# A change to a kernel

A Trainium2 kernel in raw Bass. Each change is traced through the code before it is run; then its result is given, and at the end why.

## The inputs

From the reference program:

~~~python
D_MODEL = 1024
BATCH = 1
SEQ = 256
DEPTH = 2
DEC_BATCH = 8
DEC_SEQ = 8
PAST_LEN = 2048
PAGE_SIZE = 128
N_RET_HEADS = 4
RET_DK = D_MODEL // N_RET_HEADS
RET_DV = 2 * RET_DK
RET_QK = N_RET_HEADS * RET_DK
RET_V = N_RET_HEADS * RET_DV
RET_CHUNK = 128
ROPE_BASE = 10000.0
D_CONV = D_MODEL
CONV_WIDTH = 31
D_FF = ((8 * D_MODEL // 3 + 255) // 256) * 256
N_IN = 2 * RET_QK + 2 * RET_V + 2 * D_CONV + 2 * D_MODEL
EPS = 1e-6
kernel_name = "retnet_conformer_gated_hybrid_step"
_drawn_inputs = setup_inputs
def setup_inputs(seed: int = 0) -> dict:
    key = jax.random.key(seed)
    ks = jax.random.split(key, 24)
    f32 = jnp.float32
    def nrm(k, shape, scale):
        return jax.random.normal(k, shape, f32) * scale
    def gain(k, shape):
        return 1.0 + 0.02 * jax.random.normal(k, shape, f32)
    return {
        "x_prompt": nrm(ks[0], (BATCH, SEQ, D_MODEL), 1.0),
        "x_sample": nrm(ks[1], (DEC_BATCH, DEC_SEQ, D_MODEL), 1.0),
        "state_ret": nrm(ks[2], (DEPTH, DEC_BATCH, N_RET_HEADS, RET_DK, RET_DV), 0.5),
        "state_conv": nrm(ks[3], (DEPTH, DEC_BATCH, CONV_WIDTH - 1, D_CONV), 0.5),
        "g_mix_pre": gain(ks[4], (DEPTH, D_MODEL)),
        "g_mix_post": gain(ks[5], (DEPTH, D_MODEL)),
        "g_ffn_pre": gain(ks[6], (DEPTH, D_MODEL)),
        "g_ffn_post": gain(ks[7], (DEPTH, D_MODEL)),
        "w_in": nrm(ks[8], (DEPTH, D_MODEL, N_IN), D_MODEL ** -0.5),
        "b_gate": nrm(ks[9], (DEPTH, 2 * D_MODEL), 0.02),
        "ret_gn_gain": gain(ks[10], (DEPTH, RET_V)),
        "w_ret_out": nrm(ks[11], (DEPTH, RET_V, D_MODEL), RET_V ** -0.5),
        "conv_w": nrm(ks[12], (DEPTH, CONV_WIDTH, D_CONV), CONV_WIDTH ** -0.5),
        "conv_b": nrm(ks[13], (DEPTH, D_CONV), 0.02),
        "conv_ln_g": gain(ks[14], (DEPTH, D_CONV)),
        "conv_ln_b": nrm(ks[15], (DEPTH, D_CONV), 0.02),
        "w_conv_out": nrm(ks[16], (DEPTH, D_CONV, D_MODEL), D_CONV ** -0.5),
        "w_o": nrm(ks[17], (DEPTH, D_MODEL, D_MODEL), D_MODEL ** -0.5),
        "w_ffn_gate": nrm(ks[18], (DEPTH, D_MODEL, D_FF), D_MODEL ** -0.5),
        "w_ffn_up": nrm(ks[19], (DEPTH, D_MODEL, D_FF), D_MODEL ** -0.5),
        "w_ffn_down": nrm(ks[20], (DEPTH, D_FF, D_MODEL), D_FF ** -0.5),
    }
def setup_inputs(seed=0):
    import zlib
    import numpy as np
    out = dict(_drawn_inputs(seed))
    spreads = {}
    factors = {'g_ffn_post': 3.184,
     'b_gate': 5.913,
     'ret_gn_gain': 3.303,
     'conv_ln_g': 2.692,
     'conv_ln_b': 3.048}
    for name, (base, spread) in spreads.items():
        noise = np.random.default_rng([zlib.crc32(name.encode()), seed]).standard_normal(out[name].shape)
        drawn = base * np.exp(spread * noise) if base else spread * noise
        out[name] = __import__('jax').numpy.asarray(drawn.astype(out[name].dtype))
    for name, factor in factors.items():
        out[name] = (out[name] * factor).astype(out[name].dtype)
    return out
~~~

## The kernel

This version passes the check below. Parts that the changes do not touch are left out, as marked.

~~~python
# ... lines 1 to 3 stand in the diff
import concourse.bass as bass
from concourse import mybir
F32 = mybir.dt.float32
F32R = mybir.dt.float32r
ALU = mybir.AluOpType
ACT = mybir.ActivationFunctionType
ds = bass.ds
P = 128
D = 1024
DEPTH = 2
SEQ = 256
DB, DS = 8, 8
PAST = 2048
T = SEQ + DB * DS
HEADS = 4
DK, DV = 256, 512
TAPS = 31
PAD = TAPS - 1
FF = 2816
EPS = 1e-6
KT = D // P
FT = FF // P
VT = HEADS * DV // P
# ... lines 27 to 33 left out
SQS, SQ_RET, SQ_CONV, SQ_POST, SQ_FFN, SQ_POST2 = 44, 8, 12, 20, 28, 36
STATS, ST_X, ST_CMEAN, ST_CVAR, ST_POST, ST_FFN, ST_POST2 = 10, 1, 5, 6, 7, 8, 9
# ... lines 36 to 42 stand in the diff
BEFORE = {0: 27, 1: 25, 2: 26}
# ... lines 44 to 50 stand in the diff
    with ctx:
        def sem(name):
            return ctx.enter_context(nc.semaphore(name))
        at = [-(-nc.sbuf_base // 32) * 32]
        def sb(name, *shape, dtype=F32, offset=None):
            where = at[0] if offset is None else offset
            if offset is None:
                at[0] += -(-4 * math.prod(shape) // 32) * 32
            return nc.alloc_sbuf_tensor_at(name, [P, *shape], dtype, offset=where)
# ... lines 60 to 64 left out
        acc = sb("acc", KT, T)
# ... lines 66 to 71 left out
        par = sb("par", NPAR)
        ones_d = sb("ones_d", P)
        ones_v = sb("ones_v", P)
        eps = sb("eps", 1)
        qkv_at = at[0]
        qkv = sb("qkv", 8, T)
        sgb = sb("sgb", KT, T, offset=qkv_at)
        sq8 = sb("sq8", KT, T, offset=qkv_at)
        go_at = at[0]
        go = sb("go", VT, T)
        zhi = sb("zhi", KT, T, dtype=F32R, offset=go_at)
        zlo = sb("zlo", KT, T, dtype=F32R, offset=go_at + KT * T * 4)
# ... lines 84 to 93 stand in the diff
        vtok = sb("vtok", 3, DV)
        vshi, vslo = sb("vshi", DV, dtype=F32R), sb("vslo", DV, dtype=F32R)
        stm = sb("stm", MASKW)
# ... lines 97 to 104 stand in the diff
        vdup = sb("vdup", 4, P, offset=sqo_at + 8 * P)
        kd = sb("kd", DK, offset=sqo_at + 24 * P)
# ... lines 107 to 116 stand in the diff
        w_ready = [sem(f"w_ready{i}") for i in range(RING)]
        hi_done = sem("hi_done")
# ... lines 119 to 121 left out
        stat_done = sem("stat_done")
# ... lines 123 to 136 left out
        head_sum, conv_sum = sem("head_sum"), sem("conv_sum")
        g_hi, g_ready = sem("g_hi"), sem("g_ready")
        z_hi, z_ready = sem("z_hi"), sem("z_ready")
        m_hi, m_ready = sem("m_hi"), sem("m_ready")
# ... lines 141 to 147 left out
        conv_step, sample_conv_step = sem("conv_step"), sem("sample_conv_step")
# ... lines 149 to 152 left out
        post_step = sem("post_step")
        ffn_step = sem("ffn_step")
# ... lines 155 to 160 stand in the diff
        x_stored = sem("x_stored")
        def col(c0, n):
            return con[:, c0:c0 + n]
        def g_(c):
            return par[:, c:c + 1]
        block = ctx.enter_context(nc.Block())
        @block.sync
        def _(sp):
# ... lines 169 to 171 left out
            with sp.Fori(1, DEPTH * UNITS // RING + 1) as i:
# ... lines 173 to 175 left out
            for s in range(RING):
                sp.wait_ge(w_ready[s], (DEPTH * UNITS // RING + 1) * 16)
        @block.gpsimd
# ... lines 179 to 194 stand in the diff
                    s = b % RING
                    pool.dma_start(rs_out[(l * HEADS + hd) * DB + b], state[s][:, :, :]).then_inc(r_stored[s], 16)
                    if b == DB - 1:
                        pool.wait_ge(act_aux, (l * HEADS + hd) * AUX_ACT + 5)
                        pool.wait_ge(stat_read, l * STATS + (hd + (ST_X + 1)))
                        pool.tensor_tensor(sqo[:, 0:2, :], oT[:, 0:2, :], oT[:, 2:4, :], ALU.add).then_inc(head_sum, 1)
                        pool.wait_ge(head_sum, (l * HEADS + hd) * 4 + 1)
                        pool.tensor_tensor(sqo[:, 0, :], sqo[:, 0, :], sqo[:, 1, :], ALU.add).then_inc(head_sum, 1)
                    if b and not (last and b > RING):
                        pool.wait_ge(r_stored[(b - 1) % RING], (l * HEADS + hd) * 32 + 16 * ((b - 1) // RING + 1))
                        load(l, hd * DB + (b - 1 + RING), (b - 1) % RING)
                if not last:
                    pool.wait_ge(r_stored[RING - 1], (l * HEADS + hd) * 32 + 32)
                    load(l, hd * DB + (DB - 1 + RING), RING - 1)
                pool.wait_ge(act_aux, (l * HEADS + hd) * AUX_ACT + 7)
                pool.dma_start(rp_out[l * HEADS + hd], pst[:, :, :]).then_inc(pst_stored, 16)
                pool.wait_ge(sq_done, l * SQS + (hd + (SQ_RET + 1)))
# ... lines 212 to 251 stand in the diff
            for n in range(0, KT, 2):
                pool.wait_ge(post_step, (DEPTH - 1) * POSTS + (8 + n + 2))
                pool.dma_start(x_out[:, n:n + 2, :], x[:, n:n + 2, :]).then_inc(x_stored, 16)
            pool.wait_ge(x_stored, KT // 2 * 16)
            pool.wait_ge(par_loaded, (DEPTH + 1) * 16)
            pool.wait_ge(pst_stored, DEPTH * HEADS * 16)
        @block.tensor
        def _(pe):
# ... lines 260 to 309 left out
            def early(l, hd, j, first=False):
                H = l * HEADS + hd
                ident = con[:, C_ID:C_ID + P]
                def value_rows(c):
                    for e in range(4):
                        src = qkv[:, 4 + e, c * P:(c + 1) * P] if c < 2 else vdup[:, e, :]
# ... lines 316 to 364 left out
            def late_state(l, hd, b, d, half):
# ... lines 366 to 375 left out
                if b == DB - 1 and d == 1 and half == 1:
                    mm.then_inc(stat_done, 1)
# ... lines 378 to 416 left out
            def head(l, hd, first):
                H = l * HEADS + hd
                for j in range(HEAD_UNITS):
# ... lines 420 to 432 left out
                    unit(l, hd * 3 + (U_HEAD // RING + j // RING), j % RING, j % 4, h_tile,
                         between=None if first else lambda k: late(l, hd - 1, j, k))
                    early(l, hd, j, first)
# ... lines 436 to 438 left out
            with pe.Fori(0, DEPTH) as l:
                stat(l, 0, lambda k: sq8[:, k, :], KT, ones_d, lambda k: pe.wait_ge(sq_done, l * SQS + (k + 1))).then_inc(stat_done, 1)
# ... lines 441 to 443 left out
                with pe.Fori(1, 4) as i:
                    for j in range(4):
# ... lines 446 to 448 left out
                            pe.wait_ge(u_ready, l * 16 + i * 4 + (j - 3))
# ... lines 450 to 456 stand in the diff
                        pe.wait_ge(sg_ready, l * 16 + (13 + n))
# ... lines 458 to 461 left out
                for n in range(KT):
# ... lines 463 to 473 left out
                    for p in range(2):
                        u = U_RET + 3 * n + 1 + p
# ... lines 476 to 488 stand in the diff
                        if n % 2 == 0:
# ... lines 490 to 498 left out
                for n in range(KT):
# ... lines 500 to 504 left out
                    unit(l, u // RING, u % RING, n % 4, h_tile,
                         ready=(lambda k: pe.wait_ge(m_ready, l * 8 + (k + 1))) if n == 0 else None,
                         between=(lambda k: square_mean(l, SQ_POST, n - 1) if k == 4 else None) if n else None)
                square_mean(l, SQ_POST, KT - 1).then_inc(stat_done, 1)
                keep_clock(20)
                pe.wait_ge(stat_read, l * STATS + (ST_POST + 1))
                stat(l, 0, lambda k: sq8[:, k, :], KT, ones_d,
                     lambda k: pe.wait_ge(sq_done, l * SQS + (SQ_FFN + k + 1))).then_inc(stat_done, 1)
# ... lines 513 to 515 left out
                with pe.Fori(1, FT // 2) as i:
                    for j in range(4):
                        pe.wait_ge(ffn_step, l * (2 * FT) + i * 4 + (j - 3))
                        unit(l, i + U_GU // RING, j, j, h_tile)
                pe.wait_ge(stat_read, l * STATS + (ST_FFN + 1))
                for n in range(KT):
                    if n < 4:
                        pe.wait_ge(ffn_step, l * (2 * FT) + (2 * FT - 3 + n))
                    else:
                        pe.wait_ge(y_copied, l * 16 + (8 + n - 3))
                    for p in range(3):
                        u = U_DOWN + 3 * n + p
                        unit(l, u // RING, u % RING, n % 4, tile_of(fhi, flo), k0=8 * p, n=min(8, FT - 8 * p),
                             start=(p == 0), stop=(p == 2),
                             ready=(lambda k: pe.wait_ge(f_ready, l * FT + (k + 1))) if n == 0 else None,
                             between=(lambda k: square_mean(l, SQ_POST2, n - 1) if k == 4 else None) if n and p == 0 else None)
                square_mean(l, SQ_POST2, KT - 1).then_inc(stat_done, 1)
                keep_clock(20)
        @block.scalar
        def _(act):
# ... lines 536 to 564 left out
            def sigmoid(dst, src, bias=None):
                if bias is None:
                    act.activation(dst, src, ACT.Sigmoid).then_inc(sig_done, 1)
                else:
                    act.activation(dst, src, ACT.Sigmoid, bias=bias).then_inc(sig_done, 1)
            def late(l, hd, j):
# ... lines 571 to 576 left out
                if j == 5:
                    act.wait_ge(stat_done, l * STATS + (hd + (ST_X + 1)))
                    act.activation(oT[:, :, SEQ:T], X[:, 0:256].rearrange("p (e t) -> p e t", e=4), ACT.Copy).then_inc(stat_read, 1)
# ... lines 580 to 589 left out
            def head(l, hd, first):
                H = l * HEADS + hd
                for j in range(HEAD_UNITS):
# ... lines 593 to 604 left out
                    if j == 8:
                        act.wait_ge(rope_step, H * ROPES + ROPES)
                        act.wait_ge(v_copied, H * 4 + 4)
                        for buf, t0, n in ((kdup, 2, 2), (vdup, 4, 4)):
                            src = qkv[:, t0:t0 + n, SEQ:T].rearrange("p d (o t) -> p d o t", o=1).to_broadcast([P, n, 2, T - SEQ])
                            act.activation(buf[:, :, :].rearrange("p d (o t) -> p d o t", o=2), src, ACT.Copy).then_inc(dup_ready, 1)
                    if j == 9:
                        act.wait_ge(aux_done, H * AUX_HEAD + (A_KTS + 1))
                        act.activation(kd[:, :], aux[1][:, 0:DK], ACT.Copy, scale=con[:, ds(hd + C_KROW, 1)]).then_inc(act_aux, 1)
# ... lines 614 to 638 left out
            def halves_of_h(l, sub):
                for k in range(KT):
                    act.wait_ge(h_value, l * 16 + (8 * sub + k + 1))
                    act.activation(hhi[:, k, :], acc[:, k, :], ACT.Copy).then_inc(h_hi, 1)
# ... lines 643 to 647 left out
            def merged_half(l, n):
                act.wait_ge(merge_step, l * 16 + (2 * n + 2))
                act.activation(hhi[:, n, :], acc2[:, n, :], ACT.Copy).then_inc(m_hi, 1)
            def half_of_z(l, k):
                act.wait_ge(conv_norm, l * 24 + (16 + k + 1))
                act.activation(zhi[:, k, :], acc[:, k, :], ACT.Copy).then_inc(z_hi, 1)
# ... lines 654 to 656 left out
            with act.Fori(0, DEPTH) as l:
                act.wait_ge(stat_done, l * STATS + 1)
                rsqrt(l, X[:, 0:T], 0, 0)
                halves_of_h(l, 0)
                for n in range(KT):
                    split(l, U_CIN + 2 * n)
                    if n >= 4:
                        act.wait_ge(u_ready, l * 16 + (2 * (n - 4) + 2))
                    gemm(l, U_CIN + 2 * n)
# ... lines 666 to 672 stand in the diff
                for n in range(KT):
                    split(l, U_GB + n)
                    late(l, HEADS - 1, n)
                    gemm(l, U_GB + n)
                    sigmoid(sgb[:, n, :], bank[n % 4][:, 0:T], bias=g_(G_GATE + 8 + n))
# ... lines 678 to 687 left out
                for n in range(KT):
# ... lines 689 to 697 left out
                    if n == 2:
                        act.wait_ge(stat_done, l * STATS + (ST_CMEAN + 1))
                        act.activation(cmean[:, :], X[:, 0:T], ACT.Copy).then_inc(stat_read, 1)
                    if n == 3:
                        act.wait_ge(g_ready, l * 7 + 7)
                        for k in range(KT):
                            act.wait_ge(conv_norm, l * 24 + (k + 1))
                            act.activation(sqz[:, k, :], acc[:, k, :], ACT.Square).then_inc(sq_done, 1)
                    if n == 5:
                        log_table(l, RS_CONV)
                        act.wait_ge(stat_done, l * STATS + (ST_CVAR + 1))
                        rsqrt(l, X[:, 0:T], ST_CVAR, RS_CONV)
                    if n >= 6:
                        for k in range(4 * (n - 6), 4 * (n - 6) + 4):
# ... lines 712 to 714 left out
                            act.activation(tmp[:, k % 4, :], acc[:, k, :], ACT.Sigmoid, bias=g_(G_LNB + k)).then_inc(zsig_done, 1)
# ... lines 716 to 725 left out
                act.wait_ge(stat_done, l * STATS + (ST_POST + 1))
# ... lines 727 to 731 left out
                act.wait_ge(stat_done, l * STATS + (ST_FFN + 1))
                rsqrt(l, X[:, 0:T], ST_FFN, RS_FFN)
                halves_of_h(l, 1)
                def f_half(n):
                    act.wait_ge(ffn_step, l * (2 * FT) + (2 * n + 2))
                    act.activation(fhi[:, n, :], tmp[:, n % 4, :], ACT.Copy).then_inc(f_hi, 1)
                for n in range(FT):
                    split(l, U_GU + 2 * n)
                    if n >= 4:
                        act.wait_ge(ffn_step, l * (2 * FT) + (2 * (n - 4) + 1))
# ... lines 742 to 749 left out
                act.wait_ge(stat_done, l * STATS + (ST_POST2 + 1))
# ... lines 751 to 756 left out
        def _(dve):
# ... lines 758 to 767 left out
            def normalised(l, sub, rs, gain):
                dve.wait_ge(rstd_done, l * RSTDS + (rs + 1))
                for k in range(KT + 2):
                    if k < KT:
                        dve.scalar_tensor_tensor(out=acc[:, k, :], in0=x[:, k, :], scalar=g_(gain + k), in1=rstd[:, :],
                                                 op0=ALU.mult, op1=ALU.mult).then_inc(h_value, 1)
                    if k >= 2:
                        dve.wait_ge(h_hi, l * 16 + (8 * sub + k - 1))
                        lower(hlo[:, k - 2, :], acc[:, k - 2, :], hhi[:, k - 2, :]).then_inc(h_ready, 1)
# ... lines 777 to 793 stand in the diff
                x1, x2 = bank[2 * i][:, 0:T], bank[2 * i + 1][:, 0:T]
                dve.wait_ge(unit_done, l * UNITS + hd * HEAD_UNITS + (U_HEAD + 2 * i + 2))
# ... lines 796 to 798 left out
                for n, (a, b) in enumerate(((x1, cos), (x2, sin), (x1, sin), (x2, cos))):
                    dve.tensor_tensor(tmp[:, n, :], a, b, ALU.mult).then_inc(rope_step, 1)
# ... lines 801 to 803 left out
                dve.tensor_tensor(qkv[:, 2 * i + 1, :], tmp[:, 2, :], tmp[:, 3, :], ALU.add).then_inc(rope_step, 1)
            def update(l, hd, b, d):
# ... lines 806 to 808 left out
                dve.scalar_tensor_tensor(out=st, in0=st, scalar=con[:, ds(hd + C_CD, 1)], in1=aux[pos % 3][:, :],
                                         op0=ALU.mult, op1=ALU.add).then_inc(dve_aux, 1)
            def centre(l, hd):
                H = l * HEADS + hd
                dve.wait_ge(aux_done, H * AUX_HEAD + (A_MEAN + 1))
                mean = aux[A_MEAN % 3][:, 0:T].rearrange("p (o t) -> p o t", o=1).to_broadcast([P, 4, T])
                dve.tensor_tensor(oT[:, :, :], oT[:, :, :], mean, ALU.subtract).then_inc(dve_aux, 1)
            def normalise(l, hd, last=False):
                H = l * HEADS + hd
                dve.wait_ge(rope_step, (H + (1 if last else 2)) * ROPES)
# ... lines 819 to 821 left out
                for e in range(0, 4, 2):
                    for i in (e, e + 1):
                        dve.scalar_tensor_tensor(out=tmp[:, i, :], in0=oT[:, i, :], scalar=par[:, ds(hd * 4 + (G_RET + i), 1)],
                                                 in1=rstd[:, :], op0=ALU.mult, op1=ALU.mult).then_inc(ret_norm, 1)
# ... lines 826 to 831 stand in the diff
                dve.tensor_tensor(sg[:, j, :], bank[j][:, 0:T], sig[:, j, :], ALU.mult).then_inc(sg_ready, 1)
            def decayed_keys(l, hd):
                H = l * HEADS + hd
                dve.wait_ge(aux_done, H * AUX_HEAD + (A_KT + 1))
                dec = con[:, ds(hd * 2 + C_KDEC, 2)].rearrange("p (c o) -> p c o", o=1).to_broadcast([P, 2, DK])
                dve.tensor_tensor(kdec[:, :, :], aux[0][:, :].rearrange("p (c d) -> p c d", c=2), dec, ALU.mult).then_inc(dve_aux, 1)
# ... lines 838 to 840 left out
                own = con[:, C_OWN:C_OWN + DB].rearrange("p (b o) -> p b o", o=1).to_broadcast([P, DB, DK])
                src = khl[:, :].bitcast(F32).rearrange("p (o d) -> p o d", o=1).to_broadcast([P, DB, DK])
                dve.tensor_tensor(kdecs[:, :, :], src, own, ALU.mult).then_inc(ks_ready, 1)
# ... lines 844 to 847 left out
            def decayed_queries(l, hd, first):
                dve.wait_ge(rope_step, (l * HEADS + hd) * ROPES + ROPES)
                if not first:
                    dve.wait_ge(stat_done, l * STATS + (hd + ST_X))
                dve.tensor_tensor(qd[:, :, :], qkv[:, 0:2, SEQ:T],
                                  con[:, ds(hd * 64 + C_QDEC, 64)].rearrange("p (o t) -> p o t", o=1).to_broadcast([P, 2, 64]),
                                  ALU.mult).then_inc(qd_ready, 1)
            def masked_scores(l, hd):
                dve.wait_ge(aux_done, (l * HEADS + hd) * AUX_HEAD + (A_S + 1))
                b = aux[A_S % 3]
                dve.tensor_tensor(stm[0:64, SEQ + P:MASKW], b[0:64, SEQ + P:MASKW], con[0:64, ds(hd * MASKW + (C_MASK + SEQ + P), 64)],
# ... lines 859 to 875 stand in the diff
                        centre(l, hd - 1)
                    if j == 9:
                        decayed_keys(l, hd)
                        masked_scores(l, hd)
                        if not first:
                            normalise(l, hd - 1)
                        gate(l, hd, 0, first)
                    if j >= 9:
                        gate(l, hd, j - 8, first)
                        if j == 10:
                            decayed_queries(l, hd, first)
                values_low(l, hd)
            dve.memset(ones_d[:, :], 1.0 / D).then_inc(memset_done, 1)
# ... lines 889 to 893 left out
            with dve.Fori(0, DEPTH) as l:
                dve.wait_ge(par_loaded, l * 16 + 16)
                normalised(l, 0, 0, G_MIXPRE)
                dve.memset(up[:, :, 0:PAD], 0.0).then_inc(pad_zeroed, 1)
                dve.wait_ge(u_loaded, l * 16 + 16)
                dve.wait_ge(pad_zeroed, l + 1)
                for n in range(KT):
# ... lines 901 to 905 left out
                    dve.tensor_tensor(up[:, n, PAD:PAD + SEQ], b[:, 0:SEQ], s[:, 0:SEQ], ALU.mult).then_inc(u_ready, 1)
                    dve.tensor_tensor(us[:, n, :, PAD:PAD + DS], b[:, SEQ:T].rearrange("p (b t) -> p b t", b=DB),
# ... lines 908 to 918 stand in the diff
                    dve.wait_ge(g_hi, l * 7 + (c + 1))
                    lower(glo[:, 4 * c:4 * c + 4, :], go[:, 4 * c:4 * c + 4, :], ghi[:, 4 * c:4 * c + 4, :]).then_inc(g_ready, 1)
                for n in range(KT):
                    split(l, U_GB + n)
# ... lines 923 to 928 stand in the diff
                        dve.wait_ge(pst_stored, l * (HEADS * 16) + HEADS * 16)
                        for s in range(RING):
                            dve.wait_ge(r_stored[s], l * (HEADS * 32) + HEADS * 32)
                        gated_low(0)
# ... lines 933 to 939 stand in the diff
                    lower(glo[:, 12 + j, :], go[:, 12 + j, :], ghi[:, 12 + j, :]).then_inc(g_ready, 1)
# ... lines 941 to 952 stand in the diff
                    if n == 2:
                        dve.wait_ge(stat_read, l * STATS + (ST_CMEAN + 1))
                        for k in range(KT):
                            dve.tensor_tensor(acc[:, k, :], acc[:, k, :], cmean[:, :], ALU.subtract).then_inc(conv_norm, 1)
                    if n >= 6:
                        for k in range(4 * (n - 6), 4 * (n - 6) + 4):
                            dve.wait_ge(zsig_done, l * 8 + (k + 1))
                            dve.wait_ge(conv_norm, l * 24 + (8 + k + 1))
                            dve.scalar_tensor_tensor(out=acc[:, k, :], in0=acc[:, k, :], scalar=g_(G_LNB + k), in1=tmp[:, k % 4, :],
                                                     op0=ALU.add, op1=ALU.mult).then_inc(conv_norm, 1)
                            if k >= 2:
                                z_low(k - 2)
                    if n == 5:
                        dve.wait_ge(conv_norm, l * 24 + 8)
                        dve.wait_ge(rstd_done, l * RSTDS + (RS_CONV + 1))
                        for k in range(KT):
                            dve.scalar_tensor_tensor(out=acc[:, k, :], in0=acc[:, k, :], scalar=g_(G_LNG + k), in1=rstd[:, :],
                                                     op0=ALU.mult, op1=ALU.mult).then_inc(conv_norm, 1)
                for k in range(KT - 2, KT):
                    z_low(k)
                def merged_low(n):
                    dve.wait_ge(m_hi, l * 8 + (n + 1))
                    lower(hlo[:, n, :], acc2[:, n, :], hhi[:, n, :]).then_inc(m_ready, 1)
                for n in range(KT):
# ... lines 977 to 979 left out
                    dve.tensor_tensor(tmp[:, n % 4, :], bank[n % 4][:, 0:T], sgb[:, n, :], ALU.mult).then_inc(merge_step, 1)
                    dve.wait_ge(merge_step, l * 16 + (2 * n + 1))
                    dve.wait_ge(ret_gated, l * 8 + (n + 1))
                    dve.tensor_tensor(acc2[:, n, :], acc2[:, n, :], tmp[:, n % 4, :], ALU.add).then_inc(merge_step, 1)
# ... lines 984 to 986 left out
                def post(sub, rs, sq0, gain, u0, ustep):
                    for n in range(KT):
# ... lines 989 to 991 left out
                        dve.tensor_scalar(acc[:, n, :], bank[n % 4][:, 0:T], g_(gain + n), None, ALU.mult).then_inc(y_copied, 1)
# ... lines 993 to 995 left out
                    for n in range(0, KT, 2):
                        y = tmp[:, n % 4:n % 4 + 2, :]
                        dve.tensor_tensor(y, acc[:, n:n + 2, :], scale, ALU.mult).then_inc(post_step, 1)
                        dve.wait_ge(post_step, l * POSTS + (8 * sub + n + 1))
                        dve.tensor_tensor(x[:, n:n + 2, :], x[:, n:n + 2, :], y, ALU.add).then_inc(post_step, 1)
# ... lines 1001 to 1003 left out
                def ffn_low(n):
                    dve.wait_ge(f_hi, l * FT + (n + 1))
                    lower(flo[:, n, :], tmp[:, n % 4, :], fhi[:, n, :]).then_inc(f_ready, 1)
                for n in range(FT):
# ... lines 1008 to 1010 left out
                    if n >= 4:
                        dve.wait_ge(f_ready, l * FT + (n - 3))
                    dve.tensor_tensor(tmp[:, n % 4, :], bank[b][:, 0:T], sig[:, n % 4, :], ALU.mult).then_inc(ffn_step, 1)
# ... lines 1014 to 1016 left out
                    dve.wait_ge(ffn_step, l * (2 * FT) + (2 * n + 1))
                    dve.wait_ge(unit_done, l * UNITS + (U_GU + 2 * n + 2))
                    dve.tensor_tensor(tmp[:, n % 4, :], bank[b + 1][:, 0:T], tmp[:, n % 4, :], ALU.mult).then_inc(ffn_step, 1)
# ... lines 1020 to 1047 left out
def units_of(w_in, w_ret_out, w_conv_out, w_o, w_gate, w_up, w_down):
# ... lines 1049 to 1069 left out
    for n in range(FT):
# ... lines 1071 to 1073 left out
def kernel(x_prompt, x_sample, state_ret, state_conv, g_mix_pre, g_mix_post, g_ffn_pre, g_ffn_post, w_in, b_gate,
           ret_gn_gain, w_ret_out, conv_w, conv_b, conv_ln_g, conv_ln_b, w_conv_out, w_o, w_ffn_gate, w_ffn_up, w_ffn_down):
    import concourse.bacc as bacc
    from concourse.bass_utils import run_bass_kernel_spmd
    a = {k: np.asarray(v) for k, v in locals().items() if k not in ("bacc", "run_bass_kernel_spmd")}
# ... lines 1079 to 1085 stand in the diff
    arrays = {
        "w": np.concatenate([units_of(*(a[k][l] for k in ("w_in", "w_ret_out", "w_conv_out", "w_o", "w_ffn_gate", "w_ffn_up", "w_ffn_down")))
                             for l in range(DEPTH)] + [np.zeros((RING, P, UB, P), np.float32)]),
        "xin": x.T.reshape(KT, P, T).transpose(1, 0, 2),
        "consts": constants(),
        "params": np.concatenate([params.transpose(1, 0, 2), np.zeros((1, P, NPAR), np.float32)]),
        "r_in": a["state_ret"].transpose(0, 2, 1, 3, 4).reshape(DEPTH * HEADS * DB, 2, P, DV).transpose(0, 2, 1, 3),
        "c_in": c_in,
    }
    arrays = {k: np.ascontiguousarray(v) for k, v in arrays.items()}
    outs = {
        "x_out": (P, KT, T), "rp_out": (DEPTH * HEADS, P, 2, DV), "rs_out": (DEPTH * HEADS * DB, P, 2, DV),
        "cp_out": (DEPTH, P, KT, SEQ + PAD), "cs_out": (DEPTH, P, KT, DB, DS + PAD),
# ... lines 1099 to 1110 left out
~~~

## The check

Each version is built for the chip and then run in the instruction-level simulator with its race detector on. The run must end, and the outputs must be finite and agree with the reference within bounds. A version can fail by a data race, a semaphore race, a deadlock, NaN or inf, wrong values, a read of memory that it has not written, or a refusal by the build. The simulator fills memory that was never written with NaN and refuses most reads of bytes that still belong to an earlier tile.

## Change 1, to the kernel above

~~~diff
--- before.py
+++ after.py
@@ -1,3 +1,4 @@
+import itertools
 import math
 from contextlib import ExitStack
 import numpy as np
@@ -36,7 +37,13 @@
 RSTDS, RS_RET, RS_CONV, RS_POST, RS_FFN, RS_POST2 = 9, 1, 5, 6, 7, 8
 AUX_HEAD, AUX_ACT, AUX_DVE = 28, 8, 20
 ROPES, CONVS, POSTS = 12, TAPS, 16
-LATE_TAPS = 5
+PAST_OPS, NEW_OPS = 2 * PAD, 2 * DS
+SAMPLE_OPS = PAST_OPS + NEW_OPS
+CIN_TAPS = 3
+FIRST_HEAD_TAPS = (2, 2, 2, 2, 2, 1, 1, 1, 1, 1, 1, 2)
+HEAD_TAPS = (4, 0, 3, 0, 3, 3, 2, 2, 1, 0, 0, 0)
+GB_TAPS = (4, 2, 3, 2, 3, 3, 4, 3)
+RET_TAPS = (2, 2, 2, 2, 2)
 A_KT, A_KTS, A_S, A_V, A_P, A_U, A_PU, A_MEAN, A_VAR = 0, 1, 2, 3, 6, 8, 24, 26, 27
 READER = ([("dve", 0), ("act", 0), ("dve", 1), ("act", 1), ("act", 2), ("dve", 2), ("act", 3), ("act", 4)]
           + [("dve", 3 + i) for i in range(16)] + [("act", 5), ("act", 6), ("dve", 19), ("act", 7)])
@@ -44,7 +51,7 @@
 C_COS, C_SIN, C_MASK, C_KDEC, C_KROW, C_OWN, C_QDEC, C_CD, C_ID = 0, 320, 640, 2432, 2440, 2444, 2452, 2708, 2712
 NCONST = C_ID + P
 MASKW = 448
-G_MIXPRE, G_MIXPOST, G_FFNPRE, G_FFNPOST, G_GATE, G_RET, G_CB, G_LNG, G_LNB, G_CW = 0, 8, 16, 24, 32, 48, 64, 72, 80, 88
+G_MIXPRE, G_MIXPOST, G_FFNPRE, G_FFNPOST, G_GATE, G_RET, G_LNG, G_LNB, G_CB, G_CW = 0, 8, 16, 24, 32, 48, 64, 72, 80, 88
 NPAR = G_CW + KT * TAPS
 def program(nc, w, xin, consts, params, r_in, c_in, x_out, rp_out, rs_out, cp_out, cs_out):
     ctx = ExitStack()
@@ -84,10 +91,7 @@
         sqz = sb("sqz", KT, T, offset=go_at + KT * T * 4)
         up_at = at[0]
         up = sb("up", KT, SEQ + PAD)
-        us = sb("us", KT, DB, DS + PAD)
         stap = sb("stap", KT, DB, DS, offset=go_at + (HEADS - 1) * 4 * T * 4)
-        acc2 = sb("acc2", KT, T, offset=up_at)
-        csum = sb("csum", 4, T, offset=up_at + 4 * KT * T)
         head_at = at[0]
         kdec = sb("kdec", 2, DK)
         kdecs = sb("kdecs", DB, DK, dtype=F32R)
@@ -97,8 +101,13 @@
         qd = sb("qd", 2, DB * DS)
         pst = sb("pst", 2, DV)
         state = [sb(f"state{i}", 2, DV) for i in range(RING)]
+        sg_at = at[0]
         sg = sb("sg", 4, T)
+        oT_at = at[0]
         oT = sb("oT", 4, T)
+        past = sb("past", KT, DB, DS, offset=sg_at)
+        ptap = sb("ptap", KT, DB, DS, offset=sg_at + KT * DB * DS * 4)
+        cw = sb("cw", KT * (1 + TAPS), offset=oT_at)
         sqo_at = at[0]
         sqo = sb("sqo", 4, T)
         kdup = sb("kdup", 2, P, offset=sqo_at)
@@ -107,10 +116,15 @@
         khl = sb("khl", DK, dtype=F32R, offset=sqo_at + 32 * P)
         ghi = sb("ghi", VT, T, dtype=F32R, offset=head_at)
         glo = sb("glo", VT, T, dtype=F32R, offset=head_at + VT * T * 4)
+        acc2 = sb("acc2", KT, T, offset=head_at + 2 * VT * T * 4)
+        head_end = at[0]
+        us_at = at[0]
+        us = sb("us", KT, DB, DS + PAD)
+        pairs = sb("pairs", 2, T, offset=us_at)
         fhi = sb("fhi", FT, T, dtype=F32R, offset=go_at)
         flo = sb("flo", FT, T, dtype=F32R, offset=go_at + FT * T * 4)
         assert at[0] <= SBUF_END, at[0] - SBUF_END
-        assert head_at + 2 * VT * T * 4 <= at[0] and go_at + 2 * FT * T * 4 <= at[0]
+        assert head_at + (2 * VT + KT) * T * 4 <= head_end and go_at + 2 * FT * T * 4 <= sg_at
         bank = [ctx.enter_context(nc.psum_tensor(f"bank{i}", [P, 512], F32)) for i in range(8)]
         aux = bank[4:7]
         X = bank[7]
@@ -155,6 +169,7 @@
         x_loaded, par_loaded, con_loaded = sem("x_loaded"), sem("par_loaded"), sem("con_loaded")
         u_loaded = sem("u_loaded")
         u_saved = sem("u_saved")
+        cw_loaded = sem("cw_loaded")
         r_loaded = [sem(f"r_loaded{i}") for i in range(RING)]
         r_stored = [sem(f"r_stored{i}") for i in range(RING)]
         pst_stored = sem("pst_stored")
@@ -179,16 +194,36 @@
         def _(pool):
             def load(l, j, s):
                 pool.dma_start(state[s][:, :, :], r_in[l * (HEADS * DB) + j]).then_inc(r_loaded[s], 16)
-            def sample_conv_tap(l, k, first=False):
+            def window(buf, t0, n):
+                return buf[:, :, :, t0:t0 + n]
+            def past_taps(l):
+                weights = cw[:, KT:KT * (1 + TAPS)].rearrange("p (n k) -> p n k", n=KT)
+                bias = cw[:, 0:KT].rearrange("p (n b t) -> p n b t", b=1, t=1).to_broadcast([P, KT, DB, DS])
+                pool.wait_ge(u_loaded, l * 16 + 16)
+                pool.wait_ge(cw_loaded, l * 16 + 16)
+                for k in range(PAD):
+                    n = min(DS, PAD - k)
+                    tap = weights[:, :, k:k + 1].rearrange("p n (b t) -> p n b t", b=1).to_broadcast([P, KT, DB, n])
+                    if k:
+                        pool.wait_ge(sample_conv_step, l * SAMPLE_OPS + 2 * k - 1)
+                    pool.tensor_tensor(window(ptap if k else past, 0, n), window(us, k, n), tap, ALU.mult).then_inc(sample_conv_step, 1)
+                    if k:
+                        pool.wait_ge(sample_conv_step, l * SAMPLE_OPS + 2 * k)
+                        pool.tensor_tensor(window(past, 0, n), window(past, 0, n), window(ptap, 0, n), ALU.add).then_inc(sample_conv_step, 1)
+                pool.wait_ge(sample_conv_step, l * SAMPLE_OPS + PAST_OPS - 1)
+                pool.tensor_tensor(window(us, 0, DS), past[:, :, :, :], bias, ALU.add).then_inc(sample_conv_step, 1)
+            def new_taps(l):
+                weights = par[:, G_CW:G_CW + KT * TAPS].rearrange("p (n k) -> p n k", n=KT)
                 out = acc[:, :, SEQ:T].rearrange("p n (b t) -> p n b t", b=DB)
-                weights = par[:, G_CW:G_CW + KT * TAPS].rearrange("p (n k) -> p n k", n=KT)
-                tap = weights[:, :, ds(k, 1)].rearrange("p n (b t) -> p n b t", b=1).to_broadcast([P, KT, DB, DS])
-                bias = par[:, G_CB:G_CB + KT].rearrange("p (n b t) -> p n b t", b=1, t=1).to_broadcast([P, KT, DB, DS])
-                if not first:
-                    pool.wait_ge(sample_conv_step, l * (2 * TAPS) + 2 * k)
-                pool.tensor_tensor(out if first else stap[:, :, :, :], us[:, :, :, ds(k, DS)], tap, ALU.mult).then_inc(sample_conv_step, 1)
-                pool.wait_ge(sample_conv_step, l * (2 * TAPS) + 2 * k + 1)
-                pool.tensor_tensor(out, out, bias if first else stap[:, :, :, :], ALU.add).then_inc(sample_conv_step, 1)
+                for i in range(DS):
+                    k, t0 = TAPS - DS + i, DS - 1 - i
+                    n = DS - t0
+                    tap = weights[:, :, k:k + 1].rearrange("p n (b t) -> p n b t", b=1).to_broadcast([P, KT, DB, n])
+                    pool.wait_ge(sample_conv_step, l * SAMPLE_OPS + PAST_OPS + 2 * i)
+                    pool.tensor_tensor(window(stap, 0, n), window(us, PAD, n), tap, ALU.mult).then_inc(sample_conv_step, 1)
+                    pool.wait_ge(sample_conv_step, l * SAMPLE_OPS + PAST_OPS + 2 * i + 1)
+                    pool.tensor_tensor(out if t0 == 0 else window(us, t0, n), window(us, t0, n), window(stap, 0, n),
+                                       ALU.add).then_inc(sample_conv_step, 1)
             def head(l, hd, last):
                 for b in range(DB):
                     pool.wait_ge(dve_aux, (l * HEADS + hd) * AUX_DVE + (3 + 2 * b + 2))
@@ -212,40 +247,56 @@
                 pool.tensor_tensor(sqo[:, 0:2, :], sqo[:, 0:2, :], sqo[:, 2:4, :], ALU.add).then_inc(head_sum, 1)
                 pool.wait_ge(head_sum, (l * HEADS + hd) * 4 + 3)
                 pool.tensor_tensor(sqo[:, 0, :], sqo[:, 0, :], sqo[:, 1, :], ALU.add).then_inc(head_sum, 1)
-                if not last:
-                    for i in range(LATE_TAPS):
-                        sample_conv_tap(l, hd * LATE_TAPS + (TAPS - (HEADS - 1) * LATE_TAPS + i))
-            def sum_of_tiles(l, out, src, step):
-                pool.tensor_tensor(out[:, 0:4, :], src[:, 0:4, :], src[:, 4:8, :], ALU.add).then_inc(conv_sum, 1)
-                pool.wait_ge(conv_sum, l * 6 + (step + 1))
-                pool.tensor_tensor(out[:, 0:2, :], out[:, 0:2, :], out[:, 2:4, :], ALU.add).then_inc(conv_sum, 1)
-                pool.wait_ge(conv_sum, l * 6 + (step + 2))
-                pool.tensor_tensor(out[:, 0, :], out[:, 0, :], out[:, 1, :], ALU.add).then_inc(conv_sum, 1)
+            def sum_of_squares(l):
+                pool.tensor_tensor(sqz[:, 0:4, :], sqz[:, 0:4, :], sqz[:, 4:8, :], ALU.add).then_inc(conv_sum, 1)
+                pool.wait_ge(conv_sum, l * 7 + 5)
+                pool.tensor_tensor(sqz[:, 0:2, :], sqz[:, 0:2, :], sqz[:, 2:4, :], ALU.add).then_inc(conv_sum, 1)
+                pool.wait_ge(conv_sum, l * 7 + 6)
+                pool.tensor_tensor(sqz[:, 0, :], sqz[:, 0, :], sqz[:, 1, :], ALU.add).then_inc(conv_sum, 1)
+            def conv_pair_sum(l, pair):
+                pool.wait_ge(conv_step, l * (KT * CONVS) + (pair + 1) * 2 * CONVS)
+                if pair == 3:
+                    pool.wait_ge(conv_sum, l * 7 + 2)
+                elif pair == 2:
+                    pool.wait_ge(conv_sum, l * 7 + 1)
+                else:
+                    pool.wait_ge(sample_conv_step, (l + 1) * SAMPLE_OPS)
+                a = acc[:, 0:2, :] if pair == 1 else pairs[:, :, :]
+                pool.tensor_tensor(pairs[:, :, :], a, acc[:, 2 * pair:2 * pair + 2, :], ALU.add).then_inc(conv_sum, 1)
+            def load_past(l):
+                pool.dma_start(us[:, :, :, :], c_in[l]).then_inc(u_loaded, 16)
+                pool.dma_start(cw[:, :], params[l, :, G_CB:NPAR]).then_inc(cw_loaded, 16)
             pool.dma_start(par[:, :], params[0]).then_inc(par_loaded, 16)
             pool.wait_ge(w_ready[1], 16)
+            load_past(0)
             pool.dma_start(con[:, :], consts).then_inc(con_loaded, 16)
-            with pool.Fori(0, DEPTH) as l:
-                pool.dma_start(us[:, :, :, :], c_in[l]).then_inc(u_loaded, 16)
+            for l in range(DEPTH):
                 for s in range(RING):
                     load(l, s, s)
+                if l == 0:
+                    past_taps(0)
                 pool.wait_ge(u_ready, l * 16 + 16)
                 pool.dma_start(cp_out[l], up[:, :, :]).then_inc(u_saved, 16)
+                pool.wait_ge(sample_conv_step, l * SAMPLE_OPS + PAST_OPS)
                 pool.dma_start(cs_out[l], us[:, :, :, :]).then_inc(u_saved, 16)
-                for k in range(TAPS - (HEADS - 1) * LATE_TAPS):
-                    sample_conv_tap(l, k, k == 0)
-                with pool.Fori(0, HEADS - 1) as hd:
+                pool.wait_ge(u_saved, l * 32 + 32)
+                new_taps(l)
+                for hd in range(HEADS - 1):
                     head(l, hd, False)
-                pool.wait_ge(conv_step, l * (KT * CONVS) + KT * CONVS)
-                pool.wait_ge(sample_conv_step, l * (2 * TAPS) + 2 * TAPS)
-                pool.wait_ge(u_saved, l * 32 + 32)
-                sum_of_tiles(l, csum, acc, 0)
+                conv_pair_sum(l, 1)
                 head(l, HEADS - 1, True)
+                conv_pair_sum(l, 2)
+                conv_pair_sum(l, 3)
+                pool.wait_ge(conv_sum, l * 7 + 3)
+                pool.tensor_tensor(pairs[:, 0, :], pairs[:, 0, :], pairs[:, 1, :], ALU.add).then_inc(conv_sum, 1)
                 pool.wait_ge(sq_done, l * SQS + (SQ_CONV + KT))
-                sum_of_tiles(l, sqz, sqz, 3)
-                pool.wait_ge(u_saved, l * 32 + 32)
-                pool.wait_ge(sample_conv_step, l * (2 * TAPS) + 2 * TAPS)
+                sum_of_squares(l)
                 for s in range(RING):
                     pool.wait_ge(r_stored[s], l * (HEADS * 32) + HEADS * 32)
+                if l + 1 < DEPTH:
+                    pool.wait_ge(m_ready, l * 8 + 8)
+                    load_past(l + 1)
+                    past_taps(l + 1)
                 pool.wait_ge(unit_done, l * UNITS + UNITS)
                 pool.wait_ge(y_copied, l * 16 + 16)
                 pool.dma_start(par[:, :], params[l + 1]).then_inc(par_loaded, 16)
@@ -450,7 +501,7 @@
                         unit(l, i, j, j, h_tile)
                 pe.wait_ge(con_loaded, 16)
                 head(l, 0, True)
-                with pe.Fori(1, HEADS) as hd:
+                for hd in range(1, HEADS):
                     head(l, hd, False)
                 for n in range(KT):
                     if n < 4:
@@ -476,13 +527,11 @@
                         unit(l, u // RING, u % RING, g + 1, tile_of(ghi, glo), k0=8 * p, start=(p == 0), stop=(p == 1),
                              ready=(lambda k: pe.wait_ge(g_ready, l * 7 + (k // 4 + 1 if k < 12 else k - 8))) if n == 0 else None)
                     if n == 1:
-                        pe.wait_ge(conv_step, l * (KT * CONVS) + KT * CONVS)
-                        pe.wait_ge(sample_conv_step, l * (2 * TAPS) + 2 * TAPS)
-                        pe.wait_ge(conv_sum, l * 6 + 3)
-                        pe.matmul(X[:, 0:T], ones_d[:, :], csum[:, 0, :], start=True, stop=True).then_inc(stat_done, 1)
+                        pe.wait_ge(conv_sum, l * 7 + 4)
+                        pe.matmul(X[:, 0:T], ones_d[:, :], pairs[:, 0, :], start=True, stop=True).then_inc(stat_done, 1)
                     if n == 4:
                         pe.wait_ge(stat_read, l * STATS + (ST_CMEAN + 1))
-                        pe.wait_ge(conv_sum, l * 6 + 6)
+                        pe.wait_ge(conv_sum, l * 7 + 7)
                         pe.matmul(X[:, 0:T], ones_d[:, :], sqz[:, 0, :], start=True, stop=True).then_inc(stat_done, 1)
                 for n in range(KT):
                     if n < 4:
@@ -666,7 +715,7 @@
                     sigmoid(sig[:, n % 4, :], bank[(2 * n) % 4][:, 0:T])
                     split(l, U_CIN + 2 * n + 1)
                 head(l, 0, True)
-                with act.Fori(1, HEADS) as hd:
+                for hd in range(1, HEADS):
                     head(l, hd, False)
                 act.wait_ge(aux_done, (l * HEADS + (HEADS - 1)) * AUX_HEAD + (A_S + 1))
                 act.wait_ge(qd_ready, l * HEADS + HEADS)
@@ -777,17 +826,17 @@
             def conv_tap(l, pair, k):
                 for i in range(2):
                     n = pair * 2 + i
-                    tap = par[:, ds(n * TAPS + (G_CW + k), 1)]
-                    out = acc[:, ds(n, 1), 0:SEQ].rearrange("p o t -> p (o t)")
-                    src = up[:, ds(n, 1), k:k + SEQ].rearrange("p o t -> p (o t)")
+                    tap = g_(G_CW + n * TAPS + k)
+                    out, src = acc[:, n, 0:SEQ], up[:, n, k:k + SEQ]
                     if k == 0:
-                        dve.tensor_scalar(out, src, tap, par[:, ds(n + G_CB, 1)], ALU.mult, ALU.add).then_inc(conv_step, 1)
+                        dve.tensor_scalar(out, src, tap, g_(G_CB + n), ALU.mult, ALU.add).then_inc(conv_step, 1)
                     else:
                         dve.wait_ge(conv_step, l * (KT * CONVS) + pair * (2 * CONVS) + (2 * (k - 1) + i + 1))
                         dve.scalar_tensor_tensor(out=out, in0=src, scalar=tap, in1=out, op0=ALU.mult, op1=ALU.add).then_inc(conv_step, 1)
-            def conv_taps(l, pair, a, b):
-                for k in range(a, b):
-                    conv_tap(l, pair, k)
+            taps_done = itertools.count()
+            def conv_taps(l, n):
+                for i in itertools.islice(taps_done, n):
+                    conv_tap(l, i // TAPS, i % TAPS)
             def rope(l, hd, i, first):
                 H = l * HEADS + hd
                 base = H * ROPES + 6 * i
@@ -826,6 +875,8 @@
                     dve.wait_ge(ret_norm, H * 6 + (e // 2 * 3 + 2))
                     dve.tensor_tensor(go[:, ds(hd * 4 + e, 2), :], tmp[:, e:e + 2, :], sg[:, e:e + 2, :], ALU.mult).then_inc(ret_norm, 1)
             def gate(l, hd, j, first):
+                if j == 0 and first:
+                    dve.wait_ge(sample_conv_step, l * SAMPLE_OPS + PAST_OPS)
                 if j == 0 and not first:
                     dve.wait_ge(ret_norm, (l * HEADS + hd) * 6)
                 dve.wait_ge(sig_done, l * SIGS + hd * 4 + (SIG_G + j + 1))
@@ -859,17 +910,13 @@
                                   ALU.mult).then_inc(sample_masked, 1)
                 dve.tensor_tensor(stm[:, 0:SEQ + P], b[:, 0:SEQ + P], con[:, ds(hd * MASKW + C_MASK, SEQ + P)], ALU.mult).then_inc(dve_aux, 1)
             def head(l, hd, first):
-                taps = (2, 1, 2, 1, 2, 1, 1, 1, 1, 0, 0, 1) if first else (5, 2, 4, 2, 4, 6, 3, 4, 1, 0, 0, 0)
+                taps = FIRST_HEAD_TAPS if first else HEAD_TAPS
                 for j in range(HEAD_UNITS):
                     split(l, U_HEAD + j, hd)
-                    t0 = 18 if first else 0
-                    t = t0 + sum(taps[:j])
                     if not first and 1 <= j <= 4:
                         for i in range(4):
-                            conv_taps(l, hd, t, t + (i < taps[j]))
-                            t += i < taps[j]
                             update(l, hd - 1, 2 * (j - 1) + i // 2, i % 2)
-                    conv_taps(l, hd, t, t0 + sum(taps[:j + 1]))
+                    conv_taps(l, taps[j])
                     if j == 1 or j == 3:
                         rope(l, hd, j // 2, first)
                     if j == 5 and not first:
@@ -908,11 +955,11 @@
                                       s[:, SEQ:T].rearrange("p (b t) -> p b t", b=DB), ALU.mult).then_inc(u_ready, 1)
                     if n >= 2:
                         dve.wait_ge(u_ready, l * 16 + 4)
-                        conv_taps(l, 0, 3 * (n - 2), 3 * (n - 1))
+                        conv_taps(l, CIN_TAPS)
                 dve.wait_ge(u_ready, l * 16 + 16)
                 dve.wait_ge(con_loaded, 16)
                 head(l, 0, True)
-                with dve.Fori(1, HEADS) as hd:
+                for hd in range(1, HEADS):
                     head(l, hd, False)
                 last = HEADS - 1
                 def gated_low(c):
@@ -923,6 +970,7 @@
                     if 1 <= n <= 4:
                         for i in range(4):
                             update(l, last, 2 * (n - 1) + i // 2, i % 2)
+                    conv_taps(l, GB_TAPS[n])
                     if n == 5:
                         centre(l, last)
                     if n == 6:
@@ -933,7 +981,7 @@
                     if n == 7:
                         gated_low(1)
                         gated_low(2)
-                dve.wait_ge(sample_conv_step, l * (2 * TAPS) + 2 * TAPS)
+                dve.wait_ge(sample_conv_step, (l + 1) * SAMPLE_OPS)
                 normalise(l, last, True)
                 for j in range(4):
                     dve.wait_ge(g_hi, l * 7 + (3 + j + 1))
@@ -941,12 +989,11 @@
                 def z_low(k):
                     dve.wait_ge(z_hi, l * 8 + (k + 1))
                     lower(zlo[:, k, :], acc[:, k, :], zhi[:, k, :]).then_inc(z_ready, 1)
-                dve.wait_ge(u_saved, l * 32 + 32)
-                dve.wait_ge(conv_step, l * (KT * CONVS) + KT * CONVS)
-                dve.wait_ge(sample_conv_step, l * (2 * TAPS) + 2 * TAPS)
                 for n in range(KT):
                     for p in range(3):
                         split(l, U_RET + 3 * n + p)
+                        if 3 * n + p < len(RET_TAPS):
+                            conv_taps(l, RET_TAPS[3 * n + p])
                     dve.wait_ge(sig_done, l * SIGS + (SIG_GA + n + 1))
                     dve.wait_ge(unit_done, l * UNITS + (U_RET + 3 * n + 3))
                     dve.tensor_tensor(acc2[:, n, :], bank[(2 * n + 1) % 4][:, 0:T], sig[:, n % 4, :], ALU.mult).then_inc(ret_gated, 1)
@@ -1079,7 +1126,7 @@
     feat = lambda v: v.reshape(DEPTH, -1, P).transpose(2, 0, 1)
     x = np.concatenate([a["x_prompt"][0], a["x_sample"].reshape(DB * DS, D)])
     params = np.concatenate(
-        [feat(a[k]) for k in ("g_mix_pre", "g_mix_post", "g_ffn_pre", "g_ffn_post", "b_gate", "ret_gn_gain", "conv_b", "conv_ln_g", "conv_ln_b")]
+        [feat(a[k]) for k in ("g_mix_pre", "g_mix_post", "g_ffn_pre", "g_ffn_post", "b_gate", "ret_gn_gain", "conv_ln_g", "conv_ln_b", "conv_b")]
         + [a["conv_w"].reshape(DEPTH, TAPS, KT, P).transpose(3, 0, 2, 1).reshape(P, DEPTH, -1)], axis=2)
     c_in = np.zeros((DEPTH, P, KT, DB, DS + PAD), np.float32)
     c_in[..., 0:PAD] = a["state_conv"].reshape(DEPTH, DB, PAD, KT, P).transpose(0, 4, 3, 1, 2)
~~~

### Trace

1. Hunks in order.
 - Constants: `PAST_OPS` = 60, `NEW_OPS` = 16, `SAMPLE_OPS` = 76, four tap tables, and parameter columns reordered (G_LNG 64, G_LNB 72, G_CB 80, G_CW 88).
 - SBUF: `us` moves behind `sqo`, and `pairs` overlays `us`. `acc2` moves behind `glo`, `past`/`ptap` overlay `sg`, and `cw` overlays `oT`. `csum` goes.
 - Semaphore: `cw_loaded` is new.
 - Pool: the sample convolution is split into `past_taps` and `new_taps`, the conv sum goes by pairs (`conv_sum` 7 per layer), and its loops become Python loops.
 - PE: the head loop is unrolled, and the cmean matmul reads `pairs` after `conv_sum` 4.
 - ACT: the head loop is unrolled.
 - DVE: taps come from a running counter. `gate` gains a wait, and three waits before the RET phase go.
 - Host: parameter order.

2. Parameters. Host order is ret_gn_gain (48..63), conv_ln_g 64, conv_ln_b 72, conv_b 80, conv_w 88. This matches the constants. `params[l, :, G_CB:NPAR]` has 336 − 80 = 256 columns, and `cw` has 8·32 = 256: bias first, then weights as (n, k). The layouts agree.

3. Is every conv tap made exactly once? CIN: n = 2..7, 6·3 = 18. First head: 2·5 + 6 + 2 = 18. Later heads: 4+3+3+3+2+2+1 = 18, three times = 54. GB: 4+2+3+2+3+3+4+3 = 24. RET: 10. The total is 124 = 4·31. `taps_done` is made once, and the `Fori` body over l is traced once, so indices are 0..123. Tap 0 is pair 0, k 0; tap 62 is pair 2, k 0; tap 123 is pair 3, k 30. Each wait `pair * 62 + 2(k-1) + i + 1` names the preceding write of the same tile. The counts close.

4. `past_taps` arithmetic. k = 0 writes `past` over all 8 columns from `us[0:8]`, increment 1. k = 1 waits 1, multiplies (2), waits 2, adds (3). k = 29 has n = 1, reads `us[29]`, and ends at 59. The bias add waits for 59 and makes 60. Output t collects us[t+k]·w[k] for t+k < 30, as needed. Every Pool result is waited for before its next use, which answers the Trainium skill's GPSIMD warning that consecutive Pool instructions are no barrier.

5. `new_taps`. i = 0: k = 23, t0 = 7, n = 1, so `us[7] += us[30]·w[23]`. i = 3: k = 26, t0 = 4, n = 4. i = 7: k = 30, t0 = 0, n = 8, output to `acc[:, :, SEQ:T]`. The tap for new element j and output t is 30 + j − t = 30 − t0 = 23 + i, so it agrees. Waits 60 + 2i and 61 + 2i are the exact counts; the layer ends at 76. `stap` is 2048 bytes in go tiles 12 and 13, and DVE waits for `(l + 1) * SAMPLE_OPS` before `normalise(l, last, True)` writes them.

6. Does writing `us[0:8]` spoil the saved state? `cs_out` is stored after 60, so columns 0..7 hold partial sums. The new state is columns 8..37. The host slice is left out, but the buffer has 38 columns for a 30-column state, and 8..37 are intact. `new_taps` writes `us` only after `u_saved` reaches l·32 + 32, with two DMAs of 16 per layer.

7. DVE writes `us[..., 30:38]` while Pool may be reading below 30 and writing 0..7. The elements are disjoint. DVE waits for `u_loaded` before its write, so the load cannot erase it. Pool waits for `u_ready` l·16 + 16 before reading columns from 30 on.

8. Space, in bytes from `head_at`: kdec 2048, kdecs to 10240, vtok to 16384, vshi/vslo to 20480, stm to 22272, qd to 22784, pst to 26880. With RING 4 (two uses per slot per head of 8), the states reach 43264 = `sg_at`. Then `oT_at` = 48384, sqo 53504, end 58624. ghi/glo end at 40960 and acc2 at 51200 ≤ 58624. The FFN halves take 56320 from `go_at`; `head_at` is 29632 above it, so they end at 26688 < 43264. Both asserts hold. The total does not grow, since `us` only moves.

9. acc2 now lies over the end of state 3, all of `sg` and part of `oT`. DVE waits for `r_stored[s]` and `pst_stored` in the GB loop. It reads `sg` and `oT` in its own last `normalise`, whose results are consumed through `g_hi` before acc2's first write. Pool's and ACT's reads of `oT` precede the statistics which that normalise needs. This closes. `up` is no longer under acc2, so taps may continue into RET; zhi/zlo stop at 20480 from `go_at`, where `up` begins.

10. past/ptap occupy 43264..47360 and cw 48384..49408, both under acc2. `load_past(l + 1)` waits for `m_ready` l·8 + 8. Each m_ready follows ACT's read (`m_hi`) and DVE's `lower` of acc2, so all eight tiles are dead. `pairs` is dead too: its matmul precedes the `stat_read` that DVE took before the merge.

11. In the next use, `sg` is protected by `dve.wait_ge(sample_conv_step, l * SAMPLE_OPS + PAST_OPS)` in `gate` j 0. Is `oT` over `cw` protected from ACT? `masked_scores` of head 0 precedes that gate, so a prompt copy into `oT` issued before head 1 might precede Pool's last read of cw. The copy lines and PE's product lines are left out. PE's head-1 unit 0 reuses bank 0, which gate 0 has to drain, so a copy done in `late` of head 0 would be ordered. The passing code also has to keep `oT` until `normalise(hd-1)`, at j 9, has read it, which suits a copy in `late`. This stays undecided by the printed lines, with no printed violation.

12. Pair sums. Pair 1 waits for conv_step 124 and all 76 sample steps, then writes `pairs` over `us`, whose store has completed. Those taps (index 61) fall in head 2 (54..71), before Pool needs them. Pair 2 waits for 186 and conv_sum 1; pair 3 waits for 248 and conv_sum 2. The last add gives 4; the squares wait for 5 and 6 and end at 7. PE waits for 4 and 7, which are those counts.

13. Can PE's wait for conv_sum 4 at n = 1 lock up? The last taps follow DVE's `split(l, U_RET + 4)`, which needs PE's units only up to the first of n = 1, ahead of that wait. Pool needs head 3 and those taps only, nothing behind PE's wait. No cycle appears.

14. Removed DVE waits. Completion of conv_step reaches DVE by Pool conv_sum, PE stat_done, ACT stat_read CMEAN, then `dve.wait_ge(stat_read, ...)` before the subtraction. u_saved reaches it through Pool's wait, `new_taps` and sample_conv_step. Both are still ordered before `acc` is rewritten and `up` reused.

15. Other Pool matters. `par` for `new_taps` was loaded before u_ready, since DVE waited for par_loaded. Its reload comes after every sample step. Operands are all SBUF fp32 with three free dimensions, and none is in PSUM. The gate wait cannot deadlock: `past_taps(0)` needs only its two loads, and `past_taps(1)` only layer 0's merge.

16. Weighing. Counts, tap algebra, aliases and parameter order all close. The riskiest closed access is the `past`/`cw` refill over acc2, closed by `pool.wait_ge(m_ready, l * 8 + 8)`. The residue is ACT's first `oT` write over `cw`, whose lines are left out. The forecast is a pass, with a data race as the main alternative.

Verdict before the run: it passes the check (chance of passing: 80 in 100).

### Result

The version passed the check. It also gave the right result on a Trainium2 chip.

## Why change 1 passed

A near version failed with a data race:

~~~text
RaceCondition: Single-core race (core 0)
READ(us_108) without proper synchronization with prior op WRITE(us_108) which is Pool instruction #73, but this READ is only synchronized with Pool instructions through #72. The current op is SDMA packets on SWDGE queue 0 (qPoolDynamic) engines 0,1,2,3,4,5,6,7,8,9,10,11,12,13,14,15 (#9 on engine 0).
Prior Instruction I-300 :  PL TensorTensor wait:S[sample_conv_step]>=59 out=[dt.float32@us_108_set:[[2432, 128], [38, 64], [1, 8]]] in=[dt.float32@past_97_set:[[512, 128], [1, 512]], dt.float32@cw_99_set:[[256, 128], [1, 8], [0, 8], [0, 8]]] op=AluOpType.add  update:S[sample_conv_step]++1
[cut]
~~~

From that version to this one:

~~~diff
--- before.py
+++ after.py
@@ -278,4 +278,5 @@
                 pool.wait_ge(u_ready, l * 16 + 16)
                 pool.dma_start(cp_out[l], up[:, :, :]).then_inc(u_saved, 16)
+                pool.wait_ge(sample_conv_step, l * SAMPLE_OPS + PAST_OPS)
                 pool.dma_start(cs_out[l], us[:, :, :, :]).then_inc(u_saved, 16)
                 pool.wait_ge(u_saved, l * 32 + 32)
@@ -875,4 +876,6 @@
                     dve.tensor_tensor(go[:, ds(hd * 4 + e, 2), :], tmp[:, e:e + 2, :], sg[:, e:e + 2, :], ALU.mult).then_inc(ret_norm, 1)
             def gate(l, hd, j, first):
+                if j == 0 and first:
+                    dve.wait_ge(sample_conv_step, l * SAMPLE_OPS + PAST_OPS)
                 if j == 0 and not first:
                     dve.wait_ge(ret_norm, (l * HEADS + hd) * 6)
~~~

The place that breaks most easily is the saving of `us`. `past_taps` ends with a Pool add that writes `window(us, 0, DS)`, and `pool.dma_start(cs_out[l], us[:, :, :, :])` then reads the whole buffer. Both are issued by Pool, but issue order does not show the add complete; here, with no drain and no later Pool compute between the two, its completion is known only through its increment, the 60th of `sample_conv_step`. The last wait inside `past_taps` is for 59. `pool.wait_ge(u_ready, l * 16 + 16)` speaks for DVE's writes and for what DVE had waited for, which does not include this add.

The near version lacked `pool.wait_ge(sample_conv_step, l * SAMPLE_OPS + PAST_OPS)` before that store. Its message names the pair: the WRITE is the add waiting for `>=59` with `past_97` and `cw_99`, and the READ is SDMA packets on `qPoolDynamic`, ordered only through #72 while the write is #73. The rule comes from the message, and the Trainium skill's GPSIMD reference agrees: completion gates what waits on the semaphore, not the next instruction.

Later, `new_taps` writes `us` only after `u_saved` reaches `l * 32 + 32`, so the store is not overtaken.

The other added wait, in `gate`, keeps DVE's writes of `sg` behind Pool's use of `past` and `ptap`, which lie over it. Its absence alone: not run.

The trace in hindsight. Step 6 decided it, loosely: "`cs_out` is stored after 60" is true, but the wait that makes it so is not quoted there, and the closing step ranks the `m_ready` refill as riskiest instead. Step 11 does quote the same threshold in `gate`.

Step 15 is false in "with three free dimensions": the operands of `conv_pair_sum`, such as `acc[:, 2 * pair:2 * pair + 2, :]`, have two, and `pairs[:, 0, :]` has one.

The recounts hold: 124 taps, 60 and 76 steps, 7 of `conv_sum`, 58624 and 51200 bytes.

Step 11 rested on left-out lines for ACT's first `oT` write over `cw`. The clean race detector run settles that for the simulator; the chip result shows correct values, not that order.

To carry over. When a Pool compute chain gains a last write to a buffer that a DMA from the Pool queue then reads, with no drain and no later Pool compute between the two, check that a wait for that last write's own increment stands before the `dma_start`; a wait for the increment before it is one short.
